# A change to a kernel

A Trainium2 kernel in raw Bass. Each change is traced through the code before it is run; then its result is given, and at the end why.

## The inputs

From the reference program:

~~~python
D_MODEL = 1024
BATCH = 1
SEQ = 512
DEPTH = 1
MEM_LEN = 256
POOL_WINDOWS = (2, 4, 8, 16)
POOL_GROUPS = 4
POOL_GROUP_DIM = D_MODEL // 8
POOL_DIM = POOL_GROUPS * POOL_GROUP_DIM
MLA_HEADS = 8
QK_NOPE_DIM = 128
QK_ROPE_DIM = 64
V_HEAD_DIM = 128
Q_LORA_RANK = 384
KV_LORA_RANK = 256
MLA_V_DIM = MLA_HEADS * V_HEAD_DIM
ROPE_THETA = 10000.0
Q_BLOCK = 128
XATTN_HEADS = 4
XATTN_HEAD_DIM = 128
XATTN_DIM = XATTN_HEADS * XATTN_HEAD_DIM
N_BRANCHES = 3
IN_SPLIT_SIZES = (POOL_DIM, Q_LORA_RANK, KV_LORA_RANK, QK_ROPE_DIM, XATTN_DIM, N_BRANCHES * D_MODEL)
D_IN = sum(IN_SPLIT_SIZES)
N_GROUPS = 4
EXPERTS_PER_GROUP = 8
N_EXPERTS = N_GROUPS * EXPERTS_PER_GROUP
TOP_K = 2
D_EXPERT = D_MODEL // 4
MOE_BLOCK = 128
RMS_EPS = 1e-6
NEG_INF = -1e30
DEPTH_2 = 2
HEAD_DIM = 64
A_Q_HEADS = 8
A_KV_HEADS = 2
WINDOW = 128
B_HEADS = 8
WIN_ROWS = 8
WIN_COLS = 16
QCOLS = 16
KCOLS = QCOLS + WIN_COLS
C_Q_HEADS = 8
C_KV_HEADS = 2
A_Q = A_Q_HEADS * HEAD_DIM
BRANCH_WIDTH = A_Q
def setup_inputs(seed=0):
    out = dict(first_inputs(seed))
    for name, value in second_inputs(seed + 1).items():
        if name != "x":
            out[name + "_2"] = value
    return out
def setup_inputs(seed=0):
    import zlib
    import numpy as np
    out = dict(_drawn_inputs(seed))
    spreads = {}
    factors = {'gate_b': 3.481,
     'q_norm_g': 3.494,
     'mem_norm_g': 3.924,
     'b_router_group': 5.914,
     'b_router_expert': 4.364,
     'ffn1_norm_2': 4.73,
     'mix_norm_2': 8.0,
     'sink_a_2': 8.0,
     'rpb_b_2': 6.037,
     'qnorm_c_2': 8.0,
     'knorm_c_2': 8.0,
     'ffn2_norm_2': 4.974,
     'final_norm_2': 2.728}
    for name, (base, spread) in spreads.items():
        noise = np.random.default_rng([zlib.crc32(name.encode()), seed]).standard_normal(out[name].shape)
        drawn = base * np.exp(spread * noise) if base else spread * noise
        out[name] = __import__('jax').numpy.asarray(drawn.astype(out[name].dtype))
    for name, factor in factors.items():
        out[name] = (out[name] * factor).astype(out[name].dtype)
    return out
~~~

## The kernel

This version passes the check below. Parts that the changes do not touch are left out, as marked.

~~~python
import math
from contextlib import ExitStack, contextmanager
import numpy as np
import concourse.bass as bass
from concourse import mybir
F32 = mybir.dt.float32
F32R = mybir.dt.float32r
I32 = mybir.dt.int32
ALU = mybir.AluOpType
ACT = mybir.ActivationFunctionType
AX = mybir.AxisListType
P = 128
D = 1024
DC = D // P
SEQ = 512
META = 16
L = SEQ + META
MEM = 256
HALF = L // 2
BANK = 512
N_ACC = 4
EPS = 1e-6
NEG = -1e30
GRID_W = 64
WIN_COLS = 16
PANEL = 8
# ... lines 27 to 30 left out
EXPERTS = 32
# ... lines 32 to 34 left out
MLA_PAIRS = 4
BRANCH_CHUNKS = 4
O4 = 8
# ... lines 38 to 44 stand in the diff
_at = 0
for _name, _n in (("ident", P), ("ones", P), ("pairs", P), ("rot64", P), ("rot32", P),
                  ("eps", 1), ("falling", PER_GROUP), ("invf", 1), ("causal", SEQ), ("rising", 16), ("rows_of", EXPERTS), ("steps", 25), ("count", P), ("ids", 16), ("w_row", 3), ("before", P), ("band", 400 + 272 + 144),
# ... lines 48 to 52 left out
G1 = {}
# ... lines 54 to 56 left out
    G1[_name] = _at
# ... lines 58 to 65 left out
class Tally:
# ... lines 67 to 70 left out
    def now(self, name):
        value = self.n.get(name, 0)
        for register, per in self.open:
            if per.get(name, 0):
                value = register * per[name] + value
        return value
    def next(self, name, k=1):
        self.n[name] = self.n.get(name, 0) + k
        return self.now(name)
    def half(self, name, plus):
# ... lines 81 to 84 left out
    def acc(self, b=None):
        if b is None:
            b, self.turn = self.turn, (self.turn + 1) % N_ACC
        return b, self.next(("acc", b))
    @contextmanager
    def loop(self, eng, times, first=0, **per):
        per = {(("acc", int(k[3:])) if k.startswith("acc") else k): v for k, v in per.items()}
        assert per["panel"] % 2 == 0, "a loop's body takes panels from both slots alike"
        before = dict(self.n)
        self.turn = first
        with eng.Fori(0, times) as i:
            self.open.append((i, per))
            yield i
            self.open.pop()
        did_all = {k: self.n.get(k, 0) - before.get(k, 0) for k in set(self.n) | set(before)}
        wrong = {k: did for k, did in did_all.items() if did not in (0, per.get(k, 0))}
        assert not wrong, f"the body of a loop counts {wrong}"
        for k, did in did_all.items():
            if did:
                self.n[k] = before.get(k, 0) + did * times
def flat(ap):
    return ap.rearrange("p a b -> p (a b)")
# ... lines 107 to 110 left out
MERGE4 = dict(panel=6, acc0=2, acc1=2, acc2=2, acc3=2, gate=4)
MERGE8 = dict(panel=8, acc0=2, acc1=2, acc2=2, acc3=2, gate=4)
# ... lines 113 to 127 left out
E_COLS = PANEL * P
W_COLS = 2 * E_COLS
PARTS = 3
class Step:
    def __init__(self, M, scores, lo, hi, turns, values, scale, mode="plain", table=None, head=None,
                 opens=False, closes=False, to=None, sink=None):
        self.M, self.scores, self.lo, self.hi, self.turns, self.values = M, scores, lo, hi, turns, values
# ... lines 135 to 153 left out
def build(nc, mem, x, meta, positions, tables, g1, g2, tab, w8, w11, wexp, y, rows_in, rows_out):
# ... lines 155 to 157 left out
    def sem(name):
        return ctx.enter_context(nc.semaphore(name))
    with ctx:
        X = sb("X", [P, DC, L])
        at = nc.sbuf_base
        h_hi = sb("h_hi", [P, DC, L], F32R)
        e_h_hi = nc.alloc_sbuf_tensor_at("e_h_hi", [P, 2 * W_COLS], F32, offset=at)
        at = nc.sbuf_base
        h_lo = sb("h_lo", [P, DC, L], F32R)
        e_h_lo = nc.alloc_sbuf_tensor_at("e_h_lo", [P, 2 * W_COLS], F32, offset=at)
        at = nc.sbuf_base
        hid_hi = sb("hid_hi", [P, HID, L], F32R)
# ... lines 170 to 176 stand in the diff
        w_hi = sb("w_hi", [P, 2, WIDE * P], F32R)
        e_w_hi = nc.alloc_sbuf_tensor_at("e_w_hi", [P, W_COLS], F32, offset=at)
        at = nc.sbuf_base
        w_lo = sb("w_lo", [P, 2, WIDE * P], F32R)
        e_w_lo = nc.alloc_sbuf_tensor_at("e_w_lo", [P, W_COLS], F32, offset=at)
        qb = sb("qb", [P, 4, L])
        kb = sb("kb", [P, 2, L])
        vb = sb("vb", [P, 2, 5, P])
        s_all = sb("s_all", [P, 4 * BANK])
        s_sb = s_all[:, 0:(AHEAD + 1) * 5 * P].rearrange("p (a c) -> p a c", c=5 * P)
        p_all = sb("p_all", [P, 2 * 2 * 3 * P])
        pT = p_all[:, 0:2 * 5 * P].rearrange("p (a b c) -> p a b c", a=2, b=5)
        t32 = sb("t32", [P, 3, L])
        cs = sb("cs", [P, 2, L])
        aux = sb("aux", [P, 2, 864])
        masks = sb("masks", [P, COLUMNS["band"][1]])
        const = sb("const", [P, RESIDENT])
        p1 = sb("p1", [P, N_G1])
# ... lines 195 to 200 left out
        ps = ctx.enter_context(nc.psum_tensor("ps", [P, 2 * N_ACC, BANK], F32))
        def table(name):
            return const[:, COLUMNS[name][0]:COLUMNS[name][0] + COLUMNS[name][1]]
        ident, ones, pairs = table("ident"), table("ones"), table("pairs")
        route_at = COLUMNS["rising"][0]
        n_route = COLUMNS["before"][0] + P - route_at
        def route_table(name):
# ... lines 208 to 217 stand in the diff
        raw_in = [sem(f"raw_in{i}") for i in range(2)]
        hi_done = sem("hi_done")
        lo_done = sem("lo_done")
        acc_full = [sem(f"acc_full{i}") for i in range(N_ACC)]
        acc_free = [sem(f"acc_free{i}") for i in range(N_ACC)]
        src_ready = sem("src_ready")
        squares = sem("squares")
        sums_ready = sem("sums_ready")
        normed_chunk = sem("normed_chunk")
        normed_hi = sem("normed_hi")
        h_ready = sem("h_ready")
        q_ready = sem("q_ready")
        raw_q = sem("raw_q")
# ... lines 231 to 241 left out
        gate_ready = sem("gate_ready")
        gate_used = sem("gate_used")
# ... lines 244 to 276 left out
        def acc(b, n):
            return ps[:, 2 * b:2 * b + 2, 0:HALF] if n == L else ps[:, 2 * b, 0:n]
# ... lines 279 to 379 left out
        def stretch(tile, at, n=E_COLS):
# ... lines 381 to 415 left out
        def _(pe):
# ... lines 417 to 423 left out
            def take(b=None):
                b, k = T.acc(b)
                pe.wait_ge(acc_free[b], k)
                return b
# ... lines 428 to 449 left out
            def h_all(n):
                return [h(k, n) for k in range(DC)]
            def norm_sum(n, src=None):
                pe.wait_ge(sums_ready, T.next("sums"))
                b = take()
                src = merged[:, 0, :] if src is None else src
                for bank, at, m in halves(n):
                    ins = pe.matmul(ps[:, 2 * b + bank, 0:m], ones, src[:, at:at + m], start=True, stop=True)
                ins.then_inc(acc_full[b], 1)
# ... lines 459 to 464 left out
            def linear(n, acts, ready=None):
                slot = panel()
                product(take(), n, [w(slot, k) for k in range(len(acts))], acts, ready)
# ... lines 468 to 579 left out
            def merge(n, o_at, deep, written=None):
                chunks = 2 * BRANCH_CHUNKS if deep else BRANCH_CHUNKS
                acts = [pair(hid_hi, hid_lo, o_at + k, n) for k in range(chunks)]
                written = written or (acc_free[ACC_O], T.now(("acc", ACC_O)) + 1)
                with T.loop(pe, 2, **(MERGE8 if deep else MERGE4)):
                    for two in range(2):
                        if deep:
                            for one in range(2):
                                linear(n, h_all(n))
                                pe.wait_ge(*written)
                                linear(n, acts)
                        else:
                            for one in range(2):
                                linear(n, h_all(n))
                            pe.wait_ge(*written)
                            slot = panel()
                            for one in range(2):
                                product(take(), n, [w(slot, 4 * one + k) for k in range(4)], acts)
            def out_proj(n):
                ready = (merged_ready, T.now("merged"))
                T.next("merged", DC)
                for d in range(DC):
                    ready = ready if d == 0 else None
                    linear(n, [pair(hid_hi, hid_lo, k, n) for k in range(DC)], ready)
            def normed():
# ... lines 605 to 621 stand in the diff
                attention(mem_steps())
            mem_written = (acc_free[ACC_O], T.now(("acc", ACC_O)) + 1)
# ... lines 624 to 633 left out
            pe.wait_ge(h_ready, T.now("h"))
# ... lines 635 to 835 left out
            def mixer():
                ready = normed()
                tiles = token_tiles(True)
                for kind in "abc":
# ... lines 840 to 856 left out
                    else:
# ... lines 858 to 864 left out
                        def query_sums(j):
# ... lines 866 to 874 left out
                            ins.then_inc(acc_full[b], 1)
# ... lines 876 to 884 left out
                        for j in range(4):
# ... lines 886 to 889 left out
                            small(rot_q if kind == "c" else rot, t32[:, (j + 1) % 3, :], L, ACC_O if j == 3 else None)
                        pe.wait_ge(q_ready, T.next("q"))
                        paired_attention(grouped_pairs(kind), GROUPED_A if kind == "a" else GROUPED_C,
# ... lines 893 to 899 stand in the diff
                mixer()
                ffn()
            norm_sum(L)
        @block.scalar
        def _(act):
            T = Tally()
            def split(m, count, width=PANEL):
                slot = m % 2
                act.wait_ge(raw_in[slot], 16 * count + 16)
                act.activation(w_hi[:, slot, 0:width * P], raw[:, slot, 0:width * P], ACT.Copy).then_inc(hi_done, 1)
            def full(b=None):
                b, k = T.acc(b)
                act.wait_ge(acc_full[b], k)
                return b, k
            def last_of_panel(b=None, then=PANEL):
                b, k = full(b)
                T.next("panel")
                split(T.n["panel"] + 1, T.half("panel", 1), then)
                return b, k
            def root(b, out, n, of):
                act.activation(out, acc(b, n), ACT.Sqrt, bias=table("eps"), scale=1.0 / of).then_inc(acc_free[b], 1)
            def norm(n, n_squares=0, src=None, of=D, to_h=False, to=None):
                if n_squares:
                    act.wait_ge(src_ready, T.next("src"))
                    for c in range(n_squares):
                        act.activation(merged[:, c, 0:n], src(c), ACT.Square).then_inc(squares, 1)
                b, k = full()
                root(b, as_acc(t32[:, 1, 0:n], n) if to is None else to, n, of)
                if to_h:
                    for c in range(DC):
                        act.wait_ge(normed_chunk, T.next("normed"))
                        act.activation(h_hi[:, c, 0:n], t32[:, 2 * (c % 2), 0:n], ACT.Copy).then_inc(normed_hi, 1)
# ... lines 932 to 960 left out
            def paired_attention(pairs, shape):
                base, turned = T.now("p_max"), T.now("p_turned")
                def exp(t, h):
# ... lines 964 to 972 left out
                    else:
                        act.activation(out, out, ACT.Exp, bias=top, scale=-1.0, accum_out=total).then_inc(p_exp, 1)
                def keep(t):
# ... lines 976 to 979 left out
                    src = turned_of(shape, 1)[:, 0:n * P].rearrange("p (m q) -> p m q", q=P)[:, :, 0:s.M]
                    act.activation(out, src, ACT.Copy).then_inc(p_copied[1], 1)
                def keep_inverse(t):
                    n = BANK if pairs[t].to != "meta" else pairs[t].M
                    full(ACC_O)
                    act.activation(spread[:, 0:n], ps[:, 2 * ACC_O + 1, 0:n], ACT.Copy).then_inc(p_spread, 1)
# ... lines 986 to 992 left out
                    if t and pairs[t - 1].closes:
                        keep_inverse(t - 1)
# ... lines 995 to 1030 stand in the diff
                T.acc()
                attention(mem_steps())
            act.wait_ge(src_ready, T.next("src"))
            for i in range(2):
                act.activation(cs[:, i, 0:SEQ], cs[:, i, 0:SEQ], ACT.Sin).then_inc(trig_ready, 1)
            several(3)
            T.acc()
            several(2)
# ... lines 1039 to 1045 stand in the diff
                last_of_panel()
                T.acc()
                for _ in range(2):
                    full()
                    last_of_panel()
                for _ in range(2):
# ... lines 1052 to 1063 stand in the diff
            norm(SEQ, to_h=True)
            full()
            T.next("panel")
# ... lines 1067 to 1070 left out
            for t in range(4):
                full(t)
                act.activation(h_rows[t], acc_flat(t), ACT.Copy).then_inc(acc_free[t], 1)
                act.drain().then_inc(h_rows_ready, 1)
            T.acc()
            T.acc()
            def keep_rows(s):
# ... lines 1078 to 1080 left out
                act.activation(y_rows[s % 2], acc_flat(2), ACT.Copy).then_inc(y_row, 1)
# ... lines 1082 to 1216 left out
        def _(ve):
            T = Tally()
            def full(b=None):
                b, k = T.acc(b)
                ve.wait_ge(acc_full[b], k)
                return b, k
            def skip(b=None):
                return T.acc(b)
            def settle():
                ve.drain()
            def rows(ap, n):
                return as_acc(ap, n)
            def two_parts(hi, lo, value, signal):
                ve.tensor_scalar(hi, value, 1.0, None, ALU.mult)
                settle()
                ve.tensor_tensor(lo, value, hi.bitcast(F32), ALU.subtract).then_inc(signal, 1)
            def norm_tail(n, src, gain, chunks, write):
                b, k = skip()
                ve.wait_ge(acc_free[b], k + 1)
                ve.reciprocal(t32[:, 1, 0:n], t32[:, 1, 0:n])
                settle()
                for c in range(chunks):
                    write(c, src(c), p_of(gain, c), t32[:, 1, 0:n])
            def p_of(gain, c):
                tile, at = gain
                return tile[:, at + c:at + c + 1]
            def to_parts(hi, lo, n):
                def write(c, v, g, r):
                    y = t32[:, 2 * (c % 2), 0:n]
                    ve.scalar_tensor_tensor(y, v, g, r, ALU.mult, ALU.mult)
                    settle()
                    two_parts(hi(c), lo(c), y, h_ready)
                return write
# ... lines 1250 to 1254 left out
                ve.tensor_tensor(total, total, tmp, ALU.add)
            def norm_of_summed(n, src, gain, write, layer=None):
                ve.drain().then_inc(sums_ready, 1)
# ... lines 1258 to 1274 stand in the diff
                    ve.tensor_tensor(tmp, part, part, ALU.mult)
                    settle()
                    ve.tensor_tensor(total, total, tmp, ALU.add)
                    settle()
            def small_tail(b, k, r, src, gain, at, chunks):
# ... lines 1280 to 1282 left out
                write = to_parts(lambda c: hid_hi[:, at + c, 0:SEQ], lambda c: hid_lo[:, at + c, 0:SEQ], SEQ)
                for c in range(chunks):
                    write(c, src[:, c, 0:SEQ], p_of(gain, c), r)
# ... lines 1286 to 1291 stand in the diff
            def scaled_raw(out, use=None):
                scaled(out, use)
                ve.drain().then_inc(raw_q, 1)
# ... lines 1295 to 1299 left out
            def copy_raw(out, n):
                copy(out, n)
                ve.drain().then_inc(raw_q, 1)
# ... lines 1303 to 1311 left out
            def turned_part(tmp, n, b=None):
                b, k = full(b)
                ve.tensor_tensor(rows(tmp, n), acc(b, n), rows(cs[:, 1, 0:n], n), ALU.mult).then_inc(acc_free[b], 1)
# ... lines 1315 to 1320 left out
            def attention(steps, kind, base=0):
                def first(t):
# ... lines 1323 to 1351 left out
                def finish(s):
# ... lines 1353 to 1356 left out
                    src = o[:, 0:BANK].rearrange("p (c q) -> p c q", c=1)
# ... lines 1358 to 1368 left out
            def paired_attention(pairs, shape, where, begun=None, later=None):
# ... lines 1370 to 1394 left out
                def keep(t):
# ... lines 1396 to 1399 left out
                    src = turned_of(shape, 0)[:, 0:n * P].rearrange("p (m q) -> p m q", q=P)[:, :, 0:s.M]
# ... lines 1401 to 1408 left out
                def finish(t):
                    settle()
                    at, src = where(pairs[t].to)
# ... lines 1412 to 1434 left out
                finish(last)
                settle()
# ... lines 1437 to 1450 stand in the diff
                        return b, k, T.now("gate")
                    def up(d, g):
                        settle()
                        b, k = full()
                        ve.wait_ge(gate_ready, g[2])
                        tmp = t32[:, 2, 0:n]
                        ve.tensor_tensor(rows(tmp, n), acc(b, n), rows(s_sb[:, d % 2, 0:n], n), ALU.mult)\
                          .then_inc(acc_free[b], 1)
                        settle()
                        at = (slice(None), bass.ds(i * 4 + d, 1), slice(0, n))
                        tmp = t32[:, 2:3, 0:n]
                        ve.tensor_tensor(merged[at], merged[at], tmp, ALU.add).then_inc(gate_used, 1)
                        if into:
                            settle()
                            two_parts(hid_hi[at], hid_lo[at], merged[at], merged_ready)
                    for two in range(2):
                        if deep:
                            for one in range(2):
                                up(2 * two + one, gate(2 * two + one))
                        else:
                            g = [gate(2 * two), gate(2 * two + 1)]
                            for one in range(2):
                                up(2 * two + one, g[one])
            def add_to_x(n, d, factor=1.0, cols=slice(0, L), b=None):
                b, k = full(b)
                x_d = X[:, bass.ds(d, 1), cols]
                if n == L:
                    x_d, src = x_d.rearrange("p o (a c) -> p (o a) c", a=2), acc(b, n)
                else:
                    src = ps[:, 2 * b:2 * b + 1, 0:n]
# ... lines 1481 to 1484 left out
            def x_seq(c):
# ... lines 1486 to 1488 left out
            def route():
# ... lines 1490 to 1497 left out
                D = s_sb[:, 1, 0:per * EXPERTS]
# ... lines 1499 to 1593 left out
                two = both.rearrange("p (s n) -> p s n", s=2)
# ... lines 1595 to 1621 left out
            def h_parts(n):
                def lo_part(c, use):
                    ve.wait_ge(normed_hi, use)
                    ve.tensor_tensor(h_lo[:, c, 0:n], t32[:, 2 * (c % 2), 0:n], h_hi[:, c, 0:n].bitcast(F32),
                                     ALU.subtract).then_inc(h_ready, 1)
                uses = {}
                def write(c, v, g, r):
                    ve.scalar_tensor_tensor(t32[:, 2 * (c % 2), 0:n], v, g, r, ALU.mult, ALU.mult)\
                      .then_inc(normed_chunk, 1)
                    uses[c] = T.next("normed")
                    if c:
                        lo_part(c - 1, uses[c - 1])
                        settle()
                    if c == DC - 1:
                        lo_part(c, uses[c])
                return write
            for s in acc_free:
                ve.sem_inc(s, 1)
            ve.sem_inc(gate_used, 2)
# ... lines 1641 to 1715 stand in the diff
            ve.tensor_tensor(qb[:, 3, 0:SEQ], qb[:, 3, 0:SEQ], t32[:, 2, 0:SEQ], ALU.add).then_inc(sums_ready, 1)
            b_q, k_q = skip()
# ... lines 1718 to 1724 stand in the diff
            with T.loop(ve, MLA_PAIRS, **MLA_LOOP) as g:
                copy_raw(t32[:, 2, 0:SEQ], SEQ)
                for half in range(2):
# ... lines 1728 to 1732 left out
                ve.drain().then_inc(q_ready, 1)
                for half in range(2):
                    copy_raw(t32[:, half, 0:SEQ], SEQ)
                for half in range(2):
                    b, k = full()
                    ve.tensor_copy(vb[:, half, 0:4, :], ps[:, 2 * b, :].rearrange("p (t c) -> p t c", c=P))\
                      .then_inc(acc_free[b], 1)
                attention(mla_steps(), "mla", g)
# ... lines 1741 to 1747 stand in the diff
                    ve.tensor_tensor(a[:, lag:SEQ], src[:, lag:SEQ], src[:, 0:SEQ - lag], ALU.add)
                    ve.tensor_copy(a[:, 0:lag], src[:, 0:lag])
                    settle()
                    src, a, c, lag = a, c, a, 2 * lag
                ve.tensor_scalar(a[:, w - 1:SEQ], src[:, w - 1:SEQ], 1.0 / w, None, ALU.mult)
                for t in range(w - 1):
                    ve.tensor_scalar(a[:, t:t + 1], src[:, t:t + 1], 1.0 / (t + 1), None, ALU.mult)
                settle()
                ve.tensor_tensor(a, a, u, ALU.subtract)
# ... lines 1757 to 1763 stand in the diff
                ve.tensor_scalar(y_g, acc(b, SEQ), p_of((p1, G1["pool_scale"]), g), None, ALU.mult)
# ... lines 1765 to 1771 stand in the diff
                add_square(SEQ, X[:, d:d + 1, META:L])
            ve.tensor_scalar(ident_r, ident, 1.0, None, ALU.mult).then_inc(ident_ready, 1)
            norm_of_summed(SEQ, x_seq, (p1, G1["ffn"]), h_parts(SEQ))
            ve.wait_ge(route_in, 16)
            ve.drain().then_inc(moe_go, 1)
# ... lines 1777 to 1806 left out
            for t in range(4):
                first, second = picked[0][t], picked[1][t]
# ... lines 1809 to 1828 left out
            def ffn(gain):
                for g in range(GROUPS):
                    T.turn = 0
                    def unit(j, c, first=False):
                        use = full()
# ... lines 1834 to 1868 left out
            def mixer():
# ... lines 1870 to 1874 left out
                for kind in "abc":
# ... lines 1876 to 1919 left out
                    if kind == "a":
                        use = full()
# ... lines 1922 to 1933 left out
                    else:
# ... lines 1935 to 1951 left out
                        ve.drain().then_inc(q_ready, 1)
# ... lines 1953 to 1955 left out
                    def chunks(to):
# ... lines 1957 to 1960 left out
                    def values():
                        copy_values(ACC_O)
                        ve.drain().then_inc(q_ready, 1)
                    def last_queries():
# ... lines 1965 to 1969 left out
                        ve.tensor_copy(qm.rearrange("p (a c) -> p a c", c=META), qb[:, 0:4, 0:META]).then_inc(q_ready, 1)
# ... lines 1971 to 1974 left out
                ve.memset(merged[:, 0, :], EPS * D / P)
                for d in range(DC):
# ... lines 1977 to 1983 stand in the diff
            ve.tensor_tensor(both, final, first, ALU.mult)
            ve.tensor_tensor(weight, final, final, ALU.mult)
# ... lines 1986 to 1988 left out
            for b in range(N_ACC):
# ... lines 1990 to 1995 left out
                ve.drain().then_inc(src_ready, 1)
            for c in range(DC):
                h = t32[:, 2 * (c % 2), :]
                ve.tensor_scalar(h[:, 0:META], X[:, c, 0:META], first[:, c:c + 1], None, ALU.mult)
                ve.tensor_scalar(h[:, META:L], X[:, c, META:L], both[:, c:c + 1], None, ALU.mult).then_inc(normed_chunk, 1)
# ... lines 2001 to 2003 left out
                ve.wait_ge(squares, T.next("squares"))
# ... lines 2005 to 2094 left out
                            several(DC, WIDE)
            low_part(PANEL)
            low_part(PANEL)
# ... lines 2098 to 2107 stand in the diff
                name = "w%d" % width
                at = T.now(name)
                T.next(name)
                src = (w8 if width == PANEL else w11)[bass.ds(at, 1), :, :].rearrange("a p n -> (a p) n")
                sp.dma_start(raw[:, m % 2, 0:width * P], src).then_inc(raw_in[m % 2], 16)
# ... lines 2113 to 2117 left out
            def e_load(n, i):
                if n > 1:
                    sp.wait_ge(*e_used(n - 2, i))
                for e in range(2):
                    sp.dma_start(e_w[n % 2][e][i], wexp[PARTS * (2 * n + e) + i, :, :]).then_inc(e_in[n % 2][PARTS * e + i], 16)
            sp.wait_ge(moe_go, 1)
            for i in range(PARTS):
                e_load(0, i)
            for t in range(4):
                sp.wait_ge(h_rows_ready, t + 1)
                sp.dma_start(rows_in[P * t:P * (t + 1), :], h_rows[t]).then_inc(rows_sent, 16)
# ... lines 2129 to 2162 left out
    at = 0
# ... lines 2164 to 2172 left out
        at, n = COLUMNS[name]
# ... lines 2174 to 2199 left out
    after = np.where(p[None, :] <= p[:, None], 0, NEG)
    put("causal", np.concatenate([np.zeros((P, SEQ - P)), after], axis=1))
    before = np.where(p[None, :] >= p[:, None], 0, NEG)
# ... lines 2203 to 2210 left out
    col = np.where(tok >= META, (tok - META) % GRID_W, tok).astype(np.float32)
    ang_a = tok.astype(np.float32)[None, :] * inv_a[p % 32][:, None]
    ang_c = np.where((p % 64 < 32)[:, None], row[None, :], col[None, :]) * inv_c[p % 16][:, None]
    for name, ang in (("a", ang_a), ("c", ang_c)):
# ... lines 2215 to 2218 left out
    out, deep = [], []
# ... lines 2220 to 2222 left out
        out.append(panels_of([b for one in lists for b in one]))
    def merge(gate_w, gate_at, up, deep_up):
        for d in range(0, DC, 2):
            if deep_up:
                for e in (d, d + 1):
                    panel(cols(gate_w, gate_at + P * e, DC))
                    panel(cols(up, P * e, DC))
            else:
                panel(cols(gate_w, gate_at + P * d, DC))
                panel(cols(gate_w, gate_at + P * (d + 1), DC))
                panel(cols(up, P * d, 4), cols(up, P * (d + 1), 4))
# ... lines 2234 to 2280 left out
        at = {"a": 0, "b": 768, "c": 2304}
        gates = 3072
        for n, kind in enumerate("abc"):
# ... lines 2284 to 2310 left out
    g1 = np.concatenate([
        columns(a["mix_norm_g"][0], a["q_norm_g"][0], a["kv_norm_g"][0], a["mem_norm_g"][0], a["ffn_norm_g"][0],
                a["final_norm_g"], a["final_norm_2"], a["ffn1_norm_2"][0], a["pool_scale"][0], a["gate_b"][0].reshape(-1)),
        np.tile(np.concatenate([a["b_router_group"][0], a["b_router_expert"][0]])[None, :], (P, 1))], axis=1)
    g2 = []
    tab = []
    which = []
    for b in (0, 1, 3):
        row, col, key_row, key_col = (v.reshape([-1 if i == at else 1 for at in range(4)]) for i, v in enumerate((
            np.arange(8), WIN_COLS * b + np.arange(WIN_COLS), np.arange(8), BLOCK_FROM[b] + np.arange(KEY_COLS))))
# ... lines 2321 to 2323 left out
        at = np.where(seen, (2 * WIN_COLS - 1) * (key_row - row + 7) + off, 15 * (2 * WIN_COLS - 1))
        at = np.broadcast_to(at, (8, WIN_COLS, 8, KEY_COLS)).reshape(P, BLOCK_KEYS)
        which.append(np.concatenate([at, np.full((P, META), 15 * (2 * WIN_COLS - 1) + 1)], axis=1))
    which = np.concatenate(which, axis=1)
# ... lines 2328 to 2361 left out
~~~

## The check

Each version is built for the chip and then run in the instruction-level simulator with its race detector on. The run must end, and the outputs must be finite and agree with the reference within bounds. A version can fail by a data race, a semaphore race, a deadlock, NaN or inf, wrong values, a read of memory that it has not written, or a refusal by the build. The simulator fills memory that was never written with NaN and refuses most reads of bytes that still belong to an earlier tile.

## Change 1, to the kernel above

~~~diff
--- before.py
+++ after.py
@@ -38,7 +38,7 @@
 MEM_O = 4
 HID = 13
 PI_IN = 3.1415925
-CONST_INS = 7 * 16
+REST_INS = 3 * 16
 ACC_T, ACC_O = 2, 3
 AHEAD = 2
 COLUMNS = {}
@@ -170,7 +170,7 @@
         e_hid_hi = nc.alloc_sbuf_tensor_at("e_hid_hi", [P, PARTS * W_COLS], F32, offset=at)
         at = nc.sbuf_base
         hid_lo = sb("hid_lo", [P, HID, L], F32R)
-        e_hid_lo = nc.alloc_sbuf_tensor_at("e_hid_lo", [P, PARTS * W_COLS], F32, offset=at)
+        e_hid_lo = nc.alloc_sbuf_tensor_at("e_hid_lo", [P, HID * L], F32, offset=at)
         merged = sb("merged", [P, DC, L])
         raw = sb("raw", [P, 2, WIDE * P])
         at = nc.sbuf_base
@@ -208,10 +208,18 @@
             at = COLUMNS[name][0] - route_at
             return masks[:, at:at + COLUMNS[name][1]]
         kr = aux[:, 0, 0:SEQ]
+        x_root, mem_root = aux[:, 1, 0:SEQ], aux[:, 0, 0:MEM]
+        x_squares, mem_squares = e_hid_lo[:, 4 * L:4 * L + DC * SEQ], e_hid_hi[:, 4 * L:4 * L + DC * MEM]
+        mem_raw = qb[:, :, :].rearrange("p a c -> p (a c)")
+        hid4_hi = hid_hi[:, 0:4, :].rearrange("p a c -> p (a c)")
+        hid4_lo = hid_lo[:, 0:4, :].rearrange("p a c -> p (a c)")
         aux_flat = flat(aux[:, :, :])
         vb_flat = vb[:, :, :, :].rearrange("p a b c -> p (a b c)")
         qm = aux_flat[:, META_QUERIES:META_QUERIES + 4 * META]
         const_in = sem("const_in")
+        x_in = [sem(f"x_in{i}") for i in range(2)]
+        mem_in = sem("mem_in")
+        rest_in = sem("rest_in")
         layer_in = sem("layer_in")
         table_in = sem("table_in")
         tab_in = [sem(f"tab_in{i}") for i in range(2)]
@@ -605,17 +613,21 @@
                 base = T.now("h")
                 T.next("h", DC)
                 return (h_ready, base)
-            norm_sum(MEM)
-            norm_sum(SEQ)
-            x_normed = (h_ready, T.next("h", DC))
-            T.next("h", DC)
+            for first, n, of in ((0, SEQ, x_squares), (DC, MEM, mem_squares)):
+                b = take()
+                for c in range(DC):
+                    pe.wait_ge(squares, first + c + 1)
+                    ins = pe.matmul(ps[:, 2 * b, 0:n], ones, of[:, n * c:n * (c + 1)], start=c == 0, stop=c == DC - 1)
+                ins.then_inc(acc_full[b], 1)
+            x_written, mem_parts = (h_ready, 0), (h_ready, DC)
+            T.next("h", 2 * DC)
             mn = [(flat(hid_hi[:, 0:4, :])[:, MEM * k:MEM * (k + 1)], flat(hid_lo[:, 0:4, :])[:, MEM * k:MEM * (k + 1)])
                   for k in range(DC)]
             tiles = token_tiles(False)
             with T.loop(pe, 2, **MEM_LOOP):
                 for hd in range(2):
-                    linear(SEQ, h_all(SEQ), x_normed if hd == 0 else None)
-                    linear(MEM, mn)
+                    linear(SEQ, h_all(SEQ), x_written if hd == 0 else None)
+                    linear(MEM, mn, mem_parts if hd == 0 else None)
                     linear(MEM, mn)
                 for hd in range(2):
                     turn_values(t32[:, hd, :], tiles[:2])
@@ -893,7 +905,7 @@
                                          lambda: turn_values(aux_flat, tiles, ACC_O))
                     merge(L, O4, False, (parts_ready, T.now("parts")))
                 out_proj(L)
-            pe.wait_ge(const_in, CONST_INS)
+            pe.wait_ge(const_in, 2 * 16)
             T.next("squares", 3 * DC)
             with T.loop(pe, LAYERS, **LAYER_LOOP):
                 ffn()
@@ -995,36 +1007,55 @@
                 keep_inverse(len(pairs) - 1)
                 T.next("p_max", 2 * len(pairs))
                 T.next("p_turned", 2 * len(pairs))
-            def merge(n, deep):
-                def gate(d):
-                    b, k = last_of_panel()
-                    act.wait_ge(gate_used, T.next("gate"))
-                    act.wait_ge(acc_free[b], k + 1)
-                    act.activation(s_sb[:, d % 2, 0:n], t32[:, d % 2, 0:n], ACT.Sigmoid).then_inc(gate_ready, 1)
-                with T.loop(act, 2, **(MERGE8 if deep else MERGE4)):
+            def merge(n, deep, branch=None):
+                with T.loop(act, 2, **(MERGE8 if deep else MERGE4)) as i:
+                    def gate(d):
+                        b, k = last_of_panel()
+                        act.wait_ge(gate_used, T.next("gate"))
+                        act.wait_ge(acc_free[b], k + 1)
+                        if branch is None:
+                            act.activation(s_sb[:, d % 2, 0:n], t32[:, d % 2, 0:n], ACT.Sigmoid).then_inc(gate_ready, 1)
+                        else:
+                            col = G1["gate_b"] + DC * branch + d
+                            act.activation(s_sb[:, d % 2, 0:n], t32[:, d % 2, 0:n], ACT.Sigmoid,
+                                           bias=p1[:, bass.ds(i * 4 + col, 1)]).then_inc(gate_ready, 1)
                     for two in range(2):
                         if deep:
                             for one in range(2):
-                                gate(one)
+                                gate(2 * two + one)
                                 last_of_panel()
                         else:
                             for one in range(2):
-                                gate(one)
+                                gate(2 * two + one)
                             full()
                             last_of_panel()
             def several(n, then=PANEL):
                 for _ in range(n):
                     last_of_panel(then=then)
+            act.dma_start(p1[:, :], g1).then_inc(const_in, 16)
             act.dma_start(const[:, :], tables[:, 0:RESIDENT]).then_inc(const_in, 16)
-            act.dma_start(p1[:, :], g1).then_inc(const_in, 16)
             causal = COLUMNS["causal"][0]
-            act.dma_start(masks[:, 0:SEQ], tables[:, causal:causal + SEQ]).then_inc(const_in, 16)
-            split(0, 0)
+            act.dma_start(cs[:, 0, 0:SEQ].bitcast(I32), positions.to_broadcast([P, SEQ])).then_inc(rest_in, 16)
+            act.dma_start(masks[:, 0:SEQ], tables[:, causal:causal + SEQ]).then_inc(rest_in, 16)
+            act.wait_ge(const_in, 2 * 16)
+            for c in range(DC):
+                if c % 4 == 0:
+                    act.wait_ge(x_in[c // 4], 16)
+                act.activation(x_squares[:, SEQ * c:SEQ * (c + 1)], X[:, c, META:L], ACT.Square).then_inc(squares, 1)
+                act.wait_ge(normed_chunk, T.next("normed"))
+                act.activation(h_hi[:, c, 0:SEQ], t32[:, 2 * (c % 2), 0:SEQ], ACT.Copy).then_inc(normed_hi, 1)
+            act.wait_ge(mem_in, 16)
+            for c in range(DC):
+                act.activation(mem_squares[:, MEM * c:MEM * (c + 1)], mem_raw[:, MEM * c:MEM * (c + 1)], ACT.Square).then_inc(squares, 1)
+                if c == 1:
+                    split(0, 0)
             split(1, 0)
-            act.wait_ge(const_in, CONST_INS)
-            mem_raw = qb[:, :, :].rearrange("p a c -> p (a c)")
-            norm(MEM, DC, lambda c: mem_raw[:, MEM * c:MEM * (c + 1)])
-            norm(SEQ, DC, lambda c: X[:, c, META:L], to_h=True)
+            for c in range(DC):
+                act.wait_ge(normed_chunk, T.next("normed"))
+                act.activation(hid4_hi[:, MEM * c:MEM * (c + 1)], t32[:, 2 * (c % 2), 0:MEM], ACT.Copy).then_inc(normed_hi, 1)
+            for out, n in ((x_root, SEQ), (mem_root, MEM)):
+                b, k = full()
+                root(b, out, n, D)
             with T.loop(act, 2, **MEM_LOOP):
                 several(6)
                 T.acc()
@@ -1039,7 +1070,7 @@
             norm(SEQ, of=256)
             several(1)
             norm(SEQ, of=384, to=s_sb[:, 2, 0:SEQ])
-            merge(SEQ, False)
+            merge(SEQ, False, 2)
             with T.loop(act, MLA_PAIRS, **MLA_LOOP):
                 last_of_panel()
                 full()
@@ -1052,12 +1083,12 @@
                     T.acc()
                 attention(mla_steps())
             several(4)
-            merge(SEQ, True)
+            merge(SEQ, True, 1)
             act.dma_start(masks[:, 0:n_route], tables[:, route_at:route_at + n_route]).then_inc(route_in, 16)
             for g in range(3):
                 T.acc()
             last_of_panel()
-            merge(SEQ, False)
+            merge(SEQ, False, 0)
             several(7)
             full()
             T.next("panel")
@@ -1258,17 +1289,6 @@
                 if layer is not None:
                     ve.wait_ge(layer_in, layer)
                 norm_tail(n, src, gain, DC, write)
-            def norm(n, src, gain, write, chunks=DC):
-                ve.drain().then_inc(src_ready, 1)
-                base = T.now("squares")
-                T.next("squares", chunks)
-                for c in range(1, chunks):
-                    if c > 1:
-                        settle()
-                    ve.wait_ge(squares, base + (c + 1))
-                    ins = ve.tensor_tensor(merged[:, 0, 0:n], merged[:, 0, 0:n], merged[:, c, 0:n], ALU.add)
-                ins.then_inc(sums_ready, 1)
-                norm_tail(n, src, gain, chunks, write)
             def sum_squares(total, tmp, parts):
                 ve.tensor_tensor(total, parts[0], parts[0], ALU.mult)
                 for part in parts[1:]:
@@ -1286,6 +1306,12 @@
             def copy(out, n, b=None):
                 b, k = full(b)
                 ve.tensor_copy(rows(out, n), acc(b, n)).then_inc(acc_free[b], 1)
+            def scaled_x(out, use=None):
+                b, k = use or full()
+                ve.tensor_tensor(out, acc(b, SEQ), x_root, ALU.mult).then_inc(acc_free[b], 1)
+            def scaled_mem(out):
+                b, k = full()
+                ve.tensor_tensor(out, acc(b, MEM), mem_root, ALU.mult).then_inc(acc_free[b], 1)
             def scaled(out, use=None):
                 b, k = use or full()
                 ve.tensor_tensor(rows(out, L), acc(b, L), rows(inverse, L), ALU.mult).then_inc(acc_free[b], 1)
@@ -1437,14 +1463,12 @@
                 for name in ("p_scores", "p_turned", "p_exp"):
                     T.next(name, 2 * len(pairs))
                 T.next("p_spread", len(closed))
-            def merge(n, deep, bias, branch, into):
+            def merge(n, deep, first, into):
                 with T.loop(ve, 2, **(MERGE8 if deep else MERGE4)) as i:
                     def gate(d):
                         b, k = full()
-                        if bias:
-                            col = G1["gate_b"] + DC * branch
-                            ve.tensor_scalar(t32[:, d % 2, 0:n], acc(b, n), p1[:, bass.ds(i * 4 + (col + d), 1)], None,
-                                             ALU.add).then_inc(acc_free[b], 1)
+                        if first:
+                            scaled_x(t32[:, d % 2, 0:n], (b, k))
                         else:
                             scaled(t32[:, d % 2, 0:n], (b, k))
                         T.next("gate")
@@ -1641,75 +1665,86 @@
             ve.memset(s_all[:, :], 0.0)
             ve.memset(weigh[:, :], 1.0)
             ve.memset(q_root[:, :], 1.0)
-            ve.memset(aux[:, 1, :], 0.0)
-            ve.wait_ge(const_in, CONST_INS)
-            mem_raw = qb[:, :, :].rearrange("p a c -> p (a c)")
-            hid4_hi = hid_hi[:, 0:4, :].rearrange("p a c -> p (a c)")
-            hid4_lo = hid_lo[:, 0:4, :].rearrange("p a c -> p (a c)")
-            norm(MEM, lambda c: mem_raw[:, MEM * c:MEM * (c + 1)], (p1, G1["mem"]),
-                 to_parts(lambda c: hid4_hi[:, MEM * c:MEM * (c + 1)],
-                          lambda c: hid4_lo[:, MEM * c:MEM * (c + 1)], MEM))
-            norm(SEQ, x_seq, (p1, G1["mix"]), h_parts(SEQ))
+            ve.memset(aux[:, 1, SEQ:], 0.0)
+            ve.memset(merged[:, :, :], 0.0)
+            ve.wait_ge(const_in, 2 * 16)
+            def parts_of(n, src, gain, hi, lo, in_):
+                def lo_part(c):
+                    ve.wait_ge(normed_hi, uses[c])
+                    ve.tensor_tensor(lo(c), t32[:, 2 * (c % 2), 0:n], hi(c).bitcast(F32), ALU.subtract).then_inc(h_ready, 1)
+                uses = []
+                for c in range(DC):
+                    if c in in_:
+                        ve.wait_ge(in_[c], 16)
+                    ve.tensor_scalar(t32[:, 2 * (c % 2), 0:n], src(c), p_of(gain, c), None, ALU.mult).then_inc(normed_chunk, 1)
+                    uses.append(T.next("normed"))
+                    if c:
+                        lo_part(c - 1)
+                        settle()
+                lo_part(DC - 1)
+            parts_of(SEQ, x_seq, (p1, G1["mix"]), lambda c: h_hi[:, c, 0:SEQ], lambda c: h_lo[:, c, 0:SEQ],
+                     {0: x_in[0], 4: x_in[1]})
             settle()
-            ve.memset(merged[:, :, :], 0.0)
+            T.next("squares", 2 * DC)
+            parts_of(MEM, lambda c: mem_raw[:, MEM * c:MEM * (c + 1)], (p1, G1["mem"]),
+                     lambda c: hid4_hi[:, MEM * c:MEM * (c + 1)], lambda c: hid4_lo[:, MEM * c:MEM * (c + 1)], {0: mem_in})
+            for root in (x_root, mem_root):
+                b, k = skip()
+                ve.wait_ge(acc_free[b], k + 1)
+                ve.reciprocal(root, root)
+            ve.wait_ge(rest_in, REST_INS)
             big, two_pi = 1.5 * 2.0 ** 23, 2 * math.pi
             c1 = 6.28125
             c2 = float(np.float32(np.round((two_pi - c1) * 2 ** 21) / 2 ** 21))
             c3 = two_pi - c1 - c2
             ang, turns, r = t32[:, 0, 0:SEQ], t32[:, 1, 0:SEQ], t32[:, 2, 0:SEQ]
+            settle()
             ve.tensor_copy(ang, cs[:, 0, 0:SEQ].bitcast(I32))
             settle()
             ve.tensor_scalar(ang, ang, table("invf"), None, ALU.mult)
             settle()
-            ve.tensor_scalar(turns, ang, 1.0 / two_pi, None, ALU.mult)
-            settle()
-            ve.tensor_scalar(turns, turns, big, None, ALU.add)
+            ve.tensor_scalar(turns, ang, 1.0 / two_pi, big, ALU.mult, ALU.add)
             settle()
             ve.tensor_scalar(turns, turns, big, None, ALU.subtract)
             settle()
             for part in (c1, c2, c3):
                 ve.scalar_tensor_tensor(ang, turns, -part, ang, ALU.mult, ALU.add)
                 settle()
-            for out, shift in ((0, math.pi / 2), (1, 0.0)):
-                ve.tensor_scalar(r, ang, shift, None, ALU.add)
-                settle()
-                ve.tensor_scalar(turns, r, math.pi, -two_pi, ALU.is_gt, ALU.mult)
-                settle()
-                ve.tensor_tensor(r, r, turns, ALU.add)
-                settle()
-                ve.tensor_scalar(turns, r, -math.pi, two_pi, ALU.is_lt, ALU.mult)
-                settle()
-                ve.tensor_tensor(r, r, turns, ALU.add)
-                settle()
-                ve.tensor_scalar(cs[:, out, 0:SEQ], r, PI_IN, -PI_IN, ALU.min, ALU.max)
-                settle()
+            ve.tensor_scalar(cs[:, 1, 0:SEQ], ang, PI_IN, -PI_IN, ALU.min, ALU.max)
+            ve.tensor_scalar(turns, ang, math.pi / 2, -two_pi, ALU.is_gt, ALU.mult)
+            settle()
+            ve.scalar_tensor_tensor(r, turns, math.pi / 2, ang, ALU.add, ALU.add)
+            settle()
+            ve.tensor_scalar(cs[:, 0, 0:SEQ], r, PI_IN, -PI_IN, ALU.min, ALU.max)
+            settle()
             ve.drain().then_inc(src_ready, 1)
             with T.loop(ve, 2, **MEM_LOOP) as g:
                 for hd in range(2):
-                    copy(qb[:, hd, 0:SEQ], SEQ)
-                    copy(kb[:, hd, 0:MEM], MEM)
-                    copy_raw(t32[:, hd, 0:MEM], MEM)
+                    scaled_x(qb[:, hd, 0:SEQ])
+                    scaled_mem(kb[:, hd, 0:MEM])
+                    scaled_mem(t32[:, hd, 0:MEM])
+                    ve.drain().then_inc(raw_q, 1)
                 for hd in range(2):
                     b, k = full()
                     ve.tensor_copy(vb[:, hd, 0:2, :], ps[:, 2 * b, 0:2 * P].rearrange("p (t c) -> p t c", c=P))\
                       .then_inc(acc_free[b], 1)
                 ve.drain().then_inc(q_ready, 1)
                 attention(mem_steps(), "mem", g)
-            copy(s_sb[:, 0, 0:SEQ], SEQ)
+            scaled_x(s_sb[:, 0, 0:SEQ])
             ve.drain().then_inc(raw_q, 1)
             for c in range(2):
-                copy(kb[:, c, 0:SEQ], SEQ)
+                scaled_x(kb[:, c, 0:SEQ])
             settle()
             sum_squares(t32[:, 0, 0:SEQ], t32[:, 1, 0:SEQ], [kb[:, c, 0:SEQ] for c in range(2)])
             ve.drain().then_inc(sums_ready, 1)
             ve.wait_ge(trig_ready, 2)
             rotated(s_sb[:, 0, 0:SEQ], s_sb[:, 1, 0:SEQ], SEQ, [(slice(0, P), kr)])
             for c in range(2):
-                copy(qb[:, c, 0:SEQ], SEQ)
+                scaled_x(qb[:, c, 0:SEQ])
             settle()
             sum_squares(qb[:, 3, 0:SEQ], t32[:, 2, 0:SEQ], [qb[:, c, 0:SEQ] for c in range(2)])
             b_kv, k_kv = skip()
-            copy(qb[:, 2, 0:SEQ], SEQ)
+            scaled_x(qb[:, 2, 0:SEQ])
             settle()
             ve.tensor_tensor(t32[:, 2, 0:SEQ], qb[:, 2, 0:SEQ], qb[:, 2, 0:SEQ], ALU.mult)
             settle()
@@ -1718,7 +1753,7 @@
             small_tail(b_kv, k_kv, t32[:, 1, 0:SEQ], kb, (p1, G1["kv"]), 11, 2)
             small_tail(b_q, k_q, s_sb[:, 2, 0:SEQ], qb, (p1, G1["q"]), 8, 3)
             settle()
-            merge(SEQ, False, True, 2, False)
+            merge(SEQ, False, True, False)
             settle()
             ve.memset(qb[64:128, 2, :], 0.0)
             ve.memset(qb[0:64, 3, :], 0.0)
@@ -1741,7 +1776,7 @@
             for g in range(4):
                 w = 2 << g
                 u, a, c = qb[:, g, 0:SEQ], t32[:, 0, 0:SEQ], t32[:, 1, 0:SEQ]
-                copy(u, SEQ)
+                scaled_x(u)
                 settle()
                 src, lag = u, 1
                 while lag < w:
@@ -1757,7 +1792,7 @@
                 settle()
                 two_parts(hid_hi[:, O4 + g, 0:SEQ], hid_lo[:, O4 + g, 0:SEQ], a, h_ready)
                 settle()
-            merge(SEQ, True, True, 1, False)
+            merge(SEQ, True, True, False)
             for g in range(4):
                 b, k = full()
                 y_g = t32[:, 0, 0:SEQ]
@@ -1765,7 +1800,7 @@
                 settle()
                 two_parts(hid_hi[:, O4 + g, 0:SEQ], hid_lo[:, O4 + g, 0:SEQ], y_g, acc_free[b])
                 settle()
-            merge(SEQ, False, True, 0, True)
+            merge(SEQ, False, True, True)
             ve.memset(merged[:, 0, :], 0.0)
             for d in range(DC):
                 add_to_x(SEQ, d, cols=slice(META, L))
@@ -1977,7 +2012,7 @@
                     add_to_x(L, d)
                     next_chunk(d, (p2, G2["ffn2"]))
             def continue_with(kind):
-                merge(L, False, False, 0, kind == "c")
+                merge(L, False, False, kind == "c")
             both, weight = share[:, 0:DC], sinks[:, 0:DC]
             final, first = p1[:, G1["final"]:G1["final"] + DC], p1[:, G1["ffn1"]:G1["ffn1"] + DC]
             settle()
@@ -2098,10 +2133,11 @@
         @block.sync
         def _(sp):
             T = Tally()
-            sp.dma_start(X[:, :, META:L], x).then_inc(const_in, 16)
-            sp.dma_start(X[:, :, 0:META], meta).then_inc(const_in, 16)
-            sp.dma_start(flat(qb[:, :, :])[:, 0:DC * MEM], mem).then_inc(const_in, 16)
-            sp.dma_start(cs[:, 0, 0:SEQ].bitcast(I32), positions.to_broadcast([P, SEQ])).then_inc(const_in, 16)
+            for half in range(2):
+                chunks = slice(DC // 2 * half, DC // 2 * (half + 1))
+                sp.dma_start(X[:, chunks, META:L], x[:, chunks, :]).then_inc(x_in[half], 16)
+            sp.dma_start(mem_raw[:, 0:DC * MEM], mem).then_inc(mem_in, 16)
+            sp.dma_start(X[:, :, 0:META], meta).then_inc(rest_in, 16)
             def load(width):
                 m = T.n.get("panel", 0)
                 sp.wait_ge(lo_done, T.next("panel"))
~~~

### Trace

1. Hunks in order.
   - `CONST_INS` becomes `REST_INS = 48`.
   - `e_hid_lo` grows to `HID * L` columns.
   - New views: `x_root`, `mem_root` in `aux`; `x_squares`, `mem_squares` in the `hid` aliases; `mem_raw`, `hid4_*`.
   - New semaphores: `x_in[2]`, `mem_in`, `rest_in`.
   - PE: sums over squares are accumulated by matmul, x first; `h` bases become 0 and 8; a later `const_in` wait becomes 32.
   - ACT: `merge` gains a bias; the prologue is rewritten.
   - VE: `norm` goes; `scaled_x` and `scaled_mem` come; `merge` loses its bias; the prologue, trig and copies change.
   - SP: x loads in halves, on separate semaphores.

2. Do the new views fit and stay apart? `x_squares` spans columns 4*528 = 2112 to 2112+4096 = 6208. The old alias had 3*2048 = 6144 columns, so 6208 would have overrun; the new one has 13*528 = 6864, exactly `hid_lo`. `mem_squares` ends at 2112+2048 = 4160, below 6144. `hid4_*` holds 2112 columns and 2048 are used, so the parts of mem end before the squares begin. `mem_raw` is `qb` flat, 2112 columns, 2048 loaded.

3. Are the inputs loaded before they are read? `const_in` gets `p1` and `const`, 32, and ACT and VE both wait for all 32. `x_in[half]` gets 16 each; ACT waits at c = 0 and 4, VE through `{0: x_in[0], 4: x_in[1]}`. `mem_in` is waited for by both. `rest_in` gets positions, masks and meta, 3*16 = 48, and VE waits for 48 before it copies `cs`. Every wait is for the full count, so no DMA's early completions can stand in for another's, which the Trainium skill's DMA page warns of when DMAs in flight share one semaphore. PE reads `ones` only after `squares`, which ACT raises after its `const_in` wait. Masks and the meta columns reach other engines through VE signals issued after the `rest_in` wait.

4. `parts_of` for x, by hand. c=0: VE writes t32 slot 0, `normed_chunk` 1. c=1: slot 2, then `lo_part(0)` waits for `normed_hi` 1, subtracts, settle. c=2 overwrites slot 0: ACT has read it (`normed_hi` 1) and VE's own read is behind the settle. c=7: writes slot 2, `lo_part(6)`, settle, `lo_part(7)`. Each `lo_part` reads a slot written before a settle. The outer `settle()` stands before mem's first write to slot 0, and the mem `uses` run 9..16. ACT calls `T.next("normed")` 8 and 8 times, so the tallies agree.

5. Can the prologue deadlock? ACT at chunk c raises `squares`, then waits for `normed_chunk` c+1, which VE raises without needing PE. VE's `lo_part(c-1)` needs `normed_hi` c, which ACT raised before it blocked on c+1. In the mem part ACT does all squares and both splits before taking `normed_chunk` 9; VE's first two writes do not need ACT, and its `lo_part(0)` only waits. The splits need raw panels, loaded by SP after the inputs; the release that starts `lo_done` is in lines left out and no printed hunk alters it. No cycle in what is shown.

6. PE sums. First trip takes accumulator 0 and waits for `squares` 1..8, the second accumulator 1 with 9..16; `start` only at c=0, `stop` only at c=7, with 512 and 256 fp32 columns, each in one bank. ACT calls `full()` twice in the same order into `x_root`, `mem_root`. VE skips twice: k=1, waits `acc_free` 2, reached by the initial `sem_inc` plus `root`. The reciprocals are followed by a settle before any use.

7. Counters of the removed code. `sums`: PE dropped two `norm_sum` calls, VE dropped two increments. `src`: ACT dropped two `T.next`, VE two drains; the trig wait is now 1 and is met once. `squares`: VE advances 2*DC, PE keeps its 3*DC, ACT still raises 16 here. `h`: VE still gives 16; x uses base 0 and mem base 8, and PE advances 16.

8. Is `qb` overwritten while mem is still being read? `scaled_x(qb...)` in the first loop follows VE's wait on ACT's second `root`, queued after all mem squares, and VE's own reads come before, with a settle between. Closed. The squares in `hid_lo` are overwritten by attention outputs only after later PE products, themselves behind the sum matmuls.

9. Does `x_root` live long enough? Its last use is the third first-layer merge. The memset was narrowed to `aux[:, 1, SEQ:]` and comes before. `kr = aux[:, 0, 0:SEQ]` overwrites only `mem_root`, after the mem loop's last `scaled_mem`. Other uses of `aux` in the first block lie in lines left out, so only the printed ones are cleared.

10. Is every x-derived product scaled, and no other? Queries of the mem attention, rope key, kv latents (2), q latents (2+1), pool inputs (4) and gates all use `scaled_x`; keys and values from mem use `scaled_mem`. MLA products start from renormalised latents and keep `copy` or `copy_raw`; `up` and the pool projection read `hid` products and need no scale. A per-token scale commutes with the contraction over D, and gains are applied before it. These operands are one PSUM and one SBUF input, legal for VectorE.

11. The gate's bias. Formerly VE added `p1[i*4 + col + d]`; now ACT takes `bias=p1[:, bass.ds(i * 4 + col, 1)]` with d already in `col`. `gate(2 * two + one)` gives d = 0..3; i=1 gives 4..7. Branches 2, 1, 0 match the old VE calls. ACT reads t32 after `acc_free[b]` k+1, raised by `scaled_x`. The Trainium skill's ScalarE page has bias added before the function as a `[128,1]` pointer operand, so sigmoid(acc*root + bias) holds. Whether a register-held offset is accepted there is the one builder question; VE used the same form as its scalar.

12. Trig. `turns` is ang/2π plus big, stored in fp32, big then subtracted: an integer either way. After reduction ang is within about ±π, so the sine needs only the clamp. For the cosine, ang > π/2 gives turns = -2π, and r = turns + π/2 + ang lies in (-π, π]. Settles separate each dependent pair; `cs[:, 0]` is rewritten long after the positions were copied out.

13. Moved `memset(merged)`: the old squares there are gone, and later readers follow it on VE behind settles or through signals. That leaves it safe.

14. Weighing: no fault found in semaphores, aliases or algebra. The riskiest new access is the write of `x_squares` past the old alias end, closed by the new `[P, HID * L]` shape; next are the dynamic bias and unseen uses of `aux`. The forecast is a pass.

Verdict before the run: it passes the check (chance of passing: 83 in 100).

### Result

The version passed the check. It also gave the right result on a Trainium2 chip.

## Why change 1 passed

A near version failed with a data race:

~~~text
RaceCondition: Single-core race (core 0)
READ(kb) without proper synchronization with prior op WRITE(kb) which is Activation instruction #317, but this READ is only synchronized with Activation instructions through #313.
Prior Instruction I-12476 : ACT Activation wait:S[src_ready]>=2 out=[dt.float32@kb_set:[[1056, 128], [1, 528]]] in=[dt.float32@X_set:[[4224, 128], [1, 528]], 0, 1, 0] func=ActivationFunctionType.Square  update:S[squares]++1
Current Instruction I-15912 : DVE TensorTensor wait:S[squares]>=1 out=[dt.float32@merged_set:[[4224, 128], [1, 16]]] in=[dt.float32@merged_set:[[4224, 128], [1, 16]], dt.float32@kb_set:[[1056, 128], [1, 16]]] op=AluOpType.add 
~~~

From that version to this one:

~~~diff
--- before.py
+++ after.py
@@ -1290,15 +1290,4 @@
                     ve.wait_ge(layer_in, layer)
                 norm_tail(n, src, gain, DC, write)
-            def norm(n, src, gain, write, chunks=DC):
-                ve.drain().then_inc(src_ready, 1)
-                base = T.now("squares")
-                T.next("squares", chunks)
-                for c in range(1, chunks):
-                    if c > 1:
-                        settle()
-                    ve.wait_ge(squares, base + (c + 1))
-                    ins = ve.tensor_tensor(merged[:, 0, 0:n], merged[:, 0, 0:n], merged[:, c, 0:n], ALU.add)
-                ins.then_inc(sums_ready, 1)
-                norm_tail(n, src, gain, chunks, write)
             def sum_squares(total, tmp, parts):
                 ve.tensor_tensor(total, parts[0], parts[0], ALU.mult)
@@ -1677,4 +1666,5 @@
             ve.memset(weigh[:, :], 1.0)
             ve.memset(q_root[:, :], 1.0)
+            ve.memset(aux[:, 1, SEQ:], 0.0)
             ve.memset(merged[:, :, :], 0.0)
             ve.wait_ge(const_in, 2 * 16)
@@ -1696,4 +1686,5 @@
                      {0: x_in[0], 4: x_in[1]})
             settle()
+            T.next("squares", 2 * DC)
             parts_of(MEM, lambda c: mem_raw[:, MEM * c:MEM * (c + 1)], (p1, G1["mem"]),
                      lambda c: hid4_hi[:, MEM * c:MEM * (c + 1)], lambda c: hid4_lo[:, MEM * c:MEM * (c + 1)], {0: mem_in})
~~~

The removed `norm` did more than arithmetic. Its `T.next("squares", chunks)` moved the Vector engine's count by 8 at each of two calls. ScalarE still raises `squares` 16 times, 8 for x and 8 for mem, but in the new prologue only PE waits for them, with literal values `first + c + 1`. Nothing in the new Vector code would advance its own tally, so the added `T.next("squares", 2 * DC)` puts the 16 back.

The near version lacks that line, and its message shows the cost. The DVE TensorTensor that adds `kb` into `merged` waits for `squares>=1`, a value the first prologue square already meets. The ACT Square that writes `kb`, #317, is not covered: the read is synchronized only through #313. With the line, the first later wait asks for 17. The printed later wait is `ve.wait_ge(squares, T.next("squares"))`, likely the one before that add, which itself stands in left-out lines.

PE needs no such line there: its `T.next("squares", 3 * DC)` still covers these 16 and 8 more. The rule comes from the code, where the later Vector wait takes its value from the engine's own running tally, and from the message.

The near version's missing `aux` memset is not what the message names; its effect alone is not run.

The trace in hindsight. Step 7 decided it, though in half a line: "VE advances 2*DC, PE keeps its 3*DC, ACT still raises 16". It did not follow that count to the later Vector wait, and step 14 ranked `x_squares` as riskiest instead.

Step 4 is false in "Each `lo_part` reads a slot written before a settle": at c=0 the `if c:` skips the settle, so `lo_part(0)` reads t32 slot 0 with none between, in both calls. The chain `normed_chunk`, ACT copy, `normed_hi` orders it.

The result settles step 11's doubt: the build takes a register-held offset for the bias. Steps 3, 5 and 9 leaned partly on left-out lines (mask and meta readers, `lo_done`, other `aux` uses); no fault showed there.

To carry over. When a helper that advances a semaphore tally is removed but another engine still raises that semaphore, check that the tally still advances by the same amount, and recompute that engine's next wait on it.
